# A change to a kernel

A Trainium2 kernel in Tile for eight cores. Each change is traced through the code before it is run; then its result is given, and at the end why.

## The inputs

From the reference program:

~~~python
D_MODEL = 1024
BATCH = 1
SEQ = 1024
DEPTH = 1
GRID_W = 64
CTX_LEN = 256
MIX_WIDTH = D_MODEL
POOL_WIDTH = MIX_WIDTH // 2
S5_WIDTH = MIX_WIDTH - POOL_WIDTH
POOL_WINDOWS = (2, 4, 8, 16)
N_POOL_GROUPS = len(POOL_WINDOWS)
POOL_CH = POOL_WIDTH // N_POOL_GROUPS
S5_GROUP = 16
S5_GROUPS = S5_WIDTH // S5_GROUP
S5_STATE = 64
D_FF = 2816
N_MOD = 9
EPS = 1e-6
DT_MIN = 1e-3
DT_MAX = 1e-1
kernel_name = "hybrid_pool_s5_macaron_dit_layer"
_drawn_inputs = setup_float32
def setup_float32(seed: int = 0) -> dict:
    key = jax.random.key(0)
    ks = jax.random.split(key, 24)
    f32 = jnp.float32
    D, F, G, P = D_MODEL, D_FF, S5_GROUPS, S5_STATE
    nrm = lambda k, shape, s: jax.random.normal(k, shape, f32) * s
    n_idx = jnp.arange(P, dtype=f32)
    log_dt = jax.random.uniform(ks[14], (DEPTH, 2, G), f32, math.log(DT_MIN), math.log(DT_MAX))
    return {
        "x": nrm(ks[0], (BATCH, SEQ, D), 1.0),
        "c": nrm(ks[1], (BATCH, D), 1.0),
        "ctx": nrm(ks[2], (BATCH, CTX_LEN, D), 1.0),
        "c_ctx": nrm(ks[3], (D,), 1.0),
        "norm_g": 1.0 + nrm(ks[4], (DEPTH, 3, D), 0.02),
        "w_ada": nrm(ks[5], (DEPTH, D, N_MOD * D), 0.5 * D ** -0.5),
        "b_ada": nrm(ks[6], (DEPTH, N_MOD * D), 0.01),
        "ffn_w1": nrm(ks[7], (DEPTH, 2, D, F), D ** -0.5),
        "ffn_w3": nrm(ks[8], (DEPTH, 2, D, F), D ** -0.5),
        "ffn_w2": nrm(ks[9], (DEPTH, 2, F, D), F ** -0.5),
        "w_in": nrm(ks[10], (DEPTH, D, MIX_WIDTH), D ** -0.5),
        "pool_w": nrm(ks[11], (DEPTH, N_POOL_GROUPS, POOL_CH, POOL_CH), POOL_CH ** -0.5),
        "pool_scale": 1.0 + nrm(ks[12], (DEPTH, POOL_WIDTH), 0.02),
        "s5_a_re": -0.5 + nrm(ks[13], (DEPTH, 2, G, P), 0.01),
        "s5_a_im": math.pi * n_idx + nrm(ks[15], (DEPTH, 2, G, P), 0.01),
        "s5_log_dt": log_dt,
        "s5_b_re": nrm(ks[16], (DEPTH, G, P, S5_GROUP), (2.0 * S5_GROUP) ** -0.5),
        "s5_b_im": nrm(ks[17], (DEPTH, G, P, S5_GROUP), (2.0 * S5_GROUP) ** -0.5),
        "s5_c_re": nrm(ks[18], (DEPTH, 2, G, S5_GROUP, P), (2.0 * P) ** -0.5),
        "s5_c_im": nrm(ks[19], (DEPTH, 2, G, S5_GROUP, P), (2.0 * P) ** -0.5),
        "s5_d": nrm(ks[20], (DEPTH, S5_WIDTH), 1.0),
        "s5_w_glu": nrm(ks[21], (DEPTH, S5_WIDTH, S5_WIDTH), S5_WIDTH ** -0.5),
        "w_out": nrm(ks[22], (DEPTH, MIX_WIDTH, D), MIX_WIDTH ** -0.5),
        "final_g": 1.0 + nrm(ks[23], (D,), 0.02),
    }
def setup_float32(seed=0):
    import zlib
    import numpy as np
    out = dict(_drawn_inputs(seed))
    spreads = {}
    factors = {'ctx': 64.0,
     'c_ctx': 64.0,
     'norm_g': 8.0,
     'b_ada': 5.814,
     'pool_scale': 70.92,
     's5_a_re': 64.0,
     's5_a_im': 51.872,
     's5_log_dt': 63.64,
     's5_b_re': 64.0,
     's5_b_im': 64.0,
     's5_c_re': 64.0,
     's5_c_im': 64.0,
     'final_g': 25.312,
     's5_d': 3.399,
     's5_w_glu': 4.553}
    for name, (base, spread) in spreads.items():
        noise = np.random.default_rng([zlib.crc32(name.encode()), seed]).standard_normal(out[name].shape)
        drawn = base * np.exp(spread * noise) if base else spread * noise
        out[name] = __import__('jax').numpy.asarray(drawn.astype(out[name].dtype))
    for name, factor in factors.items():
        out[name] = (out[name] * factor).astype(out[name].dtype)
    return out
def setup_inputs():
    return {k: jnp.asarray(v).astype(jnp.bfloat16) for k, v in setup_float32(0).items()}
~~~

## The kernel

This version passes the check below. Parts that the changes do not touch are left out, as marked.

~~~python
import math
import numpy as np
import ml_dtypes
from concourse import mybir
import concourse.bass as bass
from concourse.replica_groups import PhysicalAddress, get_dma_mask_from_physical, logical_to_physical_core_id
AF = mybir.ActivationFunctionType
ALU = mybir.AluOpType
AX = mybir.AxisListType
BF = mybir.dt.bfloat16
F32 = mybir.dt.float32
G = [list(range(8))]
ALL8 = ("core_a", "core_b", "hbm")
MAGIC = 12582912.0
TWO_PI = 6.283184
EPS = 1e-6
UP = [(0, 256), (256, 384), (640, 384), (1024, 384)]
DN = [(0, 2), (2, 3), (5, 3), (8, 3)]
def input_shard_spec():
    return {
        "x": (None, ALL8[:2], None),
        "ctx": (None, ALL8[:2], None),
# ... lines 23 to 37 left out
def _win(n, w):
    lo = w // 2
    hi = w - 1 - lo
    m = np.zeros((n, n))
    for t in range(n):
        a, b = max(t - lo, 0), min(t + hi + 1, n)
        m[t, a:b] = 1.0 / (b - a)
    return m
def _pool_table():
    t = np.zeros((4, 128, 192), np.float32)
    for k, w in enumerate((2, 4, 8, 16)):
        wr, wc = _win(16, w), _win(64, w)
        for p in range(128):
            for R in range(8):
                t[k, p, R * 16:R * 16 + 16] = wr[:, 2 * R + p // 64]
            t[k, p, 128:192] = wc[:, p % 64]
    return t.reshape(512, 192)
def _bc(ap, axis, n):
    ap = ap.unsqueeze(axis)
    shape = list(ap.shape)
    shape[axis] = n
    return ap.to_broadcast(shape)
def kernel(tc, ins, outs):
    nc = tc.nc
    out = outs[0]
    V, S, P, T = nc.vector, nc.scalar, nc.gpsimd, nc.tensor
    ET = mybir.EngineType
    def mask_to(src_phys, dst_phys):
        return get_dma_mask_from_physical(src_phys, dst_phys)
    def ppair(cc, out_ap, in_ap, sem):
        n = 0
        for arm in tc.SwitchCoreId([ET.Pool], n=128):
            me = arm.logical
            peer = me - me % 8 + ((me % 8) ^ 1)
            pp = logical_to_physical_core_id(peer, arm.node_id_4, trn_type="TRN2")
            pa = PhysicalAddress.from_phys(pp)
            mask = mask_to(arm.pa.phys, pp)
            n = bin(mask).count("1")
            cc.remote_dma(out_ap, in_ap, remote_sem=sem, pid=pa.pnc, routing_id=pa.rid, dma_engine_mask=mask)
        return n
    stream_no = [0]
    def stream():
        stream_no[0] += 1
        return "s%d" % stream_no[0]
    def pair_send(dst, src):
        with tc.collective(replica_groups=G, shared_outs=[dst], sems=1, stream=stream()) as cc:
            (recv,) = cc.sems
            n = ppair(cc, dst, src, recv)
            cc.wait_inc(recv, n, acquire=[dst])
    def all_gather(dst, src):
        with tc.collective(replica_groups=G, shared_outs=[dst], sems=1, stream=stream()) as cc:
            (recv,) = cc.sems
            cc.remote_dma_broadcast_einops(dst, src, remote_sem=recv, repeat="R p f -> S p R f")
            cc.wait_inc(recv, 16, acquire=[dst])
    def all_to_all(dst, src):
        with tc.collective(replica_groups=G, shared_outs=[dst], sems=1, stream=stream()) as cc:
            (recv,) = cc.sems
            cc.remote_dma_broadcast_einops(dst, src, remote_sem=recv, rearrange="R p S f -> S p R f")
            cc.wait_inc(recv, 16, acquire=[dst])
    ident_d = nc.inline_tensor(np.eye(128).astype(ml_dtypes.bfloat16), name="ident_c")
    pool_d = nc.inline_tensor(_pool_table(), name="pool_c")
    steps = np.concatenate([np.arange(17), np.arange(80)]).astype(np.float32)
    steps_d = nc.inline_tensor(np.tile(steps, (128, 1)), name="steps_c")
    with tc.sbuf_pool(name="sb", bufs=1) as sb, tc.psum_pool(name="ps", bufs=2) as ps, \
            tc.manual_schedule(engines={ET.PE, ET.Activation, ET.DVE, ET.SP}):
        def t_(shape, dt, name, tag=None):
            return sb.tile(shape, dt, name=name, tag=tag or name)
        cnt = [0]
        def p_(tag, shape=(128, 512), dt=F32):
            cnt[0] += 1
            return ps.tile(list(shape), dt, name="p%s%d" % (tag, cnt[0]), tag=tag)
        def act_set(n):
            S.preload_act_table_set(n)
        SILU, GELU = "silu_and_others", "gelu_apprx_tanh_and_others"
        def rsqrt_(o, i, e=EPS, eng=V):
            eng.tensor_scalar(out=o, in0=i, scalar1=e, scalar2=None, op0=ALU.add)
            P.tensor_tensor(out=o, in0=o, in1=mhalf[:].to_broadcast(list(o.shape)), op=ALU.pow)
        def dep(a, b):
            tc.add_manual_dep(a.ins, b.ins.name, mybir.DependencyInfo(mybir.DependencyClass.Sync, mybir.DependencyReason.DATA), reason="pace")
        wq = []
        def ld(o, i, after=None, depth=2):
            d = nc.sync.dma_start(out=o, in_=i)
            if len(wq) >= depth:
                dep(d, wq[-depth])
            if after is not None:
                dep(d, after)
            wq.append(d)
        def rows(ap, o, n):
            return ap.rearrange("(k p) f -> p k f", p=128)[:, o:o + n, :]
        def cols(ap, o, n):
            return ap.rearrange("(k p) f -> p k f", p=128)[:, :, o:o + n]
        def w2_slice(w2p, m):
            for i, (o, n) in enumerate(DN[:len(w2p)]):
                if o <= m < o + n:
                    return w2p[i][:, m - o, :]
        act_set(SILU)
        ident = t_([128, 128], BF, "ident")
        vecs = t_([100, 128], BF, "vecs")
        vec2 = t_([68, 128], BF, "vec2")
# ... lines 137 to 140 left out
        x_ctx = t_([64, 1024], BF, "x_ctx")
        steps_t = t_([128, 97], F32, "steps_t")
        ptab = t_([128, 192], F32, "ptab")
        b_re = t_([128, 2, 16], BF, "b_re")
# ... lines 145 to 150 left out
        D = nc.sync.dma_start
# ... lines 152 to 157 left out
        S.dma_start(out=x_own[:], in_=ins["x"][0, bass.ds(ja * 128, 128), :])
        S.dma_start(out=x_oth[:], in_=ins["x"][0, bass.ds((1 - ja) * 128, 128), :])
        pid = nc.sync.partition_id()
        jj = pid % 2
        D(out=x_ctx[0:32, :], in_=ins["ctx"][0, bass.ds(jj * 32, 32), :])
        D(out=x_ctx[32:64, :], in_=ins["ctx"][0, bass.ds((1 - jj) * 32, 32), :])
        D(out=vecs[0:72, :], in_=ins["b_ada"][0].rearrange("(r p) -> r p", p=128))
        D(out=vecs[72:96, :], in_=ins["norm_g"][0].rearrange("a (r p) -> (a r) p", p=128))
        D(out=vecs[96:100, :], in_=ins["pool_scale"][0].rearrange("(r p) -> r p", p=128))
        P.memset(vec2[:], 0.0)
        D(out=vec2[0:4, :], in_=ins["s5_a_re"][0].rearrange("d (q g) p -> (d q) (g p)", g=2))
        D(out=vec2[4:8, :], in_=ins["s5_a_im"][0].rearrange("d (q g) p -> (d q) (g p)", g=2))
        D(out=vec2[32:34, 0:32], in_=ins["s5_d"][0].rearrange("(a c) -> a c", a=2))
        D(out=vec2[64:68, 0:2], in_=ins["s5_log_dt"][0].rearrange("d (q g) -> (d q) g", g=2))
        def late_small():
            D(out=steps_t[:], in_=steps_d[:, :])
            D(out=b_re[:], in_=ins["s5_b_re"][0].rearrange("(q g) p c -> (g p) q c", g=2))
            D(out=b_im[:], in_=ins["s5_b_im"][0].rearrange("(q g) p c -> (g p) q c", g=2))
            yield
            for ri, nm in enumerate(("s5_c_re", "s5_c_im")):
                for h in range(4):
                    r0 = ri * 64 + h * 16
                    D(out=crow[r0:r0 + 16, :].rearrange("c (g p) -> c g p", g=2),
                      in_=ins[nm][0, h // 2, 2 * (h % 2):2 * (h % 2) + 2].rearrange("g c p -> c g p"))
                    if h % 2:
                        yield
            D(out=ptab[:], in_=pool_d[bass.ds((pid // 2) * 128, 128), :])
        Xt = t_([128, 2, 2, 2, 16, 2, 16], BF, "Xt")
        Yt = t_([128, 2, 2, 2, 17, 2, 16], BF, "Yt")
        P.memset(Xt[:], 0.0)
        P.memset(Yt[:], 0.0)
        halfpi = t_([128, 1], F32, "halfpi")
        ones = t_([128, 128], BF, "ones")
        ss = t_([128, 3], F32, "ss")
        V.memset(halfpi[:], math.pi / 2)
        V.memset(ones[:], 1.0 / 1024)
        V.memset(ss[:], 1.0)
        enat = t_([128, 17], F32, "enat")
        V.memset(enat[:], math.e)
        mhalf = t_([128, 1], F32, "mhalf")
        V.memset(mhalf[:], -0.5)
        sc = t_([128, 2], BF, "sc")
        S.activation(out=sc[:], in_=ccol[:], func=AF.Silu)
        vt = t_([128, 114], F32, "vt")
        mod = t_([128, 72, 2], F32, "mod")
        red, parts = [], []
        def ada_part(c0, n, nm):
            pp = p_("c", (128, n, 2))
            for i in range(n):
                T.matmul(pp[:, i, :], wada[:, (c0 + i) * 128:(c0 + i + 1) * 128], sc[:], start=True, stop=True)
            part = t_([128, n * 2], F32, "part" + nm)
            parts.append(V.tensor_copy(part[:], pp[:].rearrange("p a b -> p (a b)")))
            every = t_([128, 8, n * 2], F32, "every" + nm)
            all_gather(every[:], part[:])
            def fin():
                red.append(V.tensor_reduce(out=mod[:, c0:c0 + n, :].rearrange("p a b -> p (a b)"), in_=every[:].rearrange("p r x -> p x r"), axis=AX.X, op=ALU.add))
                V.tensor_add(mod[:, c0:c0 + n, :], mod[:, c0:c0 + n, :], _bc(vt[:, c0:c0 + n], 2, 2))
            return fin
        fin1 = ada_part(0, 16, "1")
        ld(wA[0][:], cols(ins["ffn_w1"][0, 0], *UP[0]), parts[0])
        ld(wB[0][:], cols(ins["ffn_w3"][0, 0], *UP[0]))
        junk = t_([128, 1024], BF, "junk")
        junk2 = t_([128, 1024], BF, "junk2")
        rs = t_([128, 3], F32, "rs")
        S.activation(out=junk[:], in_=x_own[:], func=AF.Square, scale=1.0 / 32, accum_out=ss[:, 0:1])
        rsqrt_(rs[:, 0:1], ss[:, 0:1], eng=P)
        V.scalar_tensor_tensor(out=junk2[:], in0=x_oth[:], scalar=1.0 / 1024, in1=x_oth[:], op0=ALU.mult, op1=ALU.mult, accum_out=ss[:, 1:2])
        rsqrt_(rs[:, 1:2], ss[:, 1:2], eng=P)
        S.activation(out=junk[0:64, :], in_=x_ctx[:], func=AF.Square, scale=1.0 / 32, accum_out=ss[0:64, 2:3])
        P.tensor_scalar(out=rs[0:64, 2:3], in0=ss[0:64, 2:3], scalar1=EPS, scalar2=None, op0=ALU.add)
        P.tensor_tensor(out=rs[0:64, 2:3], in0=rs[0:64, 2:3], in1=mhalf[0:64, :], op=ALU.pow)
        xn_own = t_([128, 1024], BF, "xn_own")
        xn_oth = t_([128, 1024], BF, "xn_oth")
# ... lines 231 to 237 left out
        V.tensor_scalar(out=xn_own[:], in0=x_own[:], scalar1=rs[:, 0:1], scalar2=None, op0=ALU.mult)
        V.tensor_scalar(out=xn_oth[:], in0=x_oth[:], scalar1=rs[:, 1:2], scalar2=None, op0=ALU.mult)
        V.tensor_scalar(out=xn_ctx[:], in0=x_ctx[:], scalar1=rs[0:64, 2:3], scalar2=None, op0=ALU.mult)
# ... lines 241 to 267 left out
        A1 = t_([128, 8, 2], F32, "A1")
        V.scalar_tensor_tensor(out=A1[:], in0=mod[:, 8:16, :], scalar=1.0, in1=_bc(vt[:, 72:80], 2, 2), op0=ALU.add, op1=ALU.mult)
        hT = t_([128, 8, 320], BF, "hT")
        for k in range(8):
# ... lines 272 to 274 left out
            for o, i, x in ((lat_o, lat_i, 0), (ctx_o, ctx_i, 1)):
                if k in (1, 3, 6):
                    S.activation(out=o, in_=i, func=AF.Identity, scale=A1[:, k, x:x + 1], bias=mod[:, k, x:x + 1])
                else:
                    V.tensor_scalar(out=o, in0=i, scalar1=A1[:, k, x:x + 1], scalar2=mod[:, k, x:x + 1], op0=ALU.mult, op1=ALU.add)
        xT = t_([128, 8, 160], F32, "xT")
        BT = t_([128, 2, 2, 2, 4, 128], BF, "BT")
# ... lines 282 to 287 left out
        dg = t_([128, 2, 128], BF, "dg")
        def xs_(ri, d, q, a, n):
            return Xt[:, ri, d, q, a:a + n].rearrange("p t g c -> p (t g c)")
        def ys_(ri, d, q, a, n):
            return Yt[:, ri, d, q, a:a + n].rearrange("p t g c -> p (t g c)")
        def s5_tables():
            for q in range(1, 4):
                V.tensor_copy(vec2[32:34, 32 * q:32 * q + 32], vec2[32:34, 0:32])
            ldc = t_([68, 2], BF, "ldc")
            V.tensor_copy(ldc[64:68, :], vec2[64:68, 0:2])
            V.tensor_copy(vec2[64:68, :].rearrange("r (g p) -> r g p", g=2), _bc(ldc[64:68, :], 2, 64))
            yield
            v2_ps = p_("d", (128, 68), BF)
            T.transpose(v2_ps[:], vec2[:], ident[0:68, 0:68])
            V.tensor_copy(vt[:, 100:108], v2_ps[:, 0:8])
            V.tensor_copy(vt[:, 108:110], v2_ps[:, 32:34])
            V.tensor_copy(vt[:, 110:114], v2_ps[:, 64:68])
            S.copy(xT[:, :, 0:128], tr_own[:])
            S.copy(xT[:, :, 128:160], tr_ctx[:])
            dt = t_([128, 4], F32, "dt")
            P.tensor_tensor(out=dt[:], in0=enat[:, 0:4], in1=vt[:, 110:114], op=ALU.pow)
            ar, ai = vt[:, 100:104], vt[:, 104:108]
            rho = t_([128, 4], F32, "rho")
            V.tensor_mul(rho[:], ar, dt[:])
            en = t_([128, 4, 17], F32, "en")
            V.tensor_tensor(out=en[:], in0=_bc(rho[:], 2, 17), in1=_bc(steps_t[:, 0:17], 1, 4), op=ALU.mult)
            P.tensor_tensor(out=en[:], in0=_bc(enat[:], 1, 4), in1=en[:], op=ALU.pow)
            un = t_([128, 4], F32, "un")
            V.scalar_tensor_tensor(out=un[:], in0=ai, scalar=1.0 / (2 * math.pi), in1=dt[:], op0=ALU.mult, op1=ALU.mult)
            rnd = t_([128, 4], F32, "rnd")
            def frac(u, r):
                V.tensor_scalar(out=r, in0=u, scalar1=MAGIC, scalar2=MAGIC, op0=ALU.add, op1=ALU.subtract)
                V.tensor_sub(u, u, r)
            frac(un[:], rnd[:])
            phi = t_([128, 4], F32, "phi")
            V.tensor_scalar(out=phi[:], in0=un[:], scalar1=16.0, scalar2=None, op0=ALU.mult)
            frac(phi[:], rnd[:])
            yield
            ang = t_([128, 4, 97], F32, "ang", "xn_own")
            r2 = t_([128, 4, 97], F32, "r2", "xn_oth")
            V.tensor_tensor(out=ang[:, :, 0:17], in0=_bc(un[:], 2, 17), in1=_bc(steps_t[:, 0:17], 1, 4), op=ALU.mult)
            V.tensor_tensor(out=ang[:, :, 17:97], in0=_bc(phi[:], 2, 80), in1=_bc(steps_t[:, 17:97], 1, 4), op=ALU.mult)
            frac(ang[:], r2[:])
            sn = t_([128, 4, 97], F32, "sn", "xn_ctx")
            S.activation(out=sn[:], in_=ang[:], func=AF.Sin, scale=TWO_PI)
            V.scalar_tensor_tensor(out=r2[:], in0=ang[:], scalar=-1.0, in1=ang[:], op0=ALU.mult, op1=ALU.max)
            cs = t_([128, 4, 97], F32, "cs", "junk2")
            S.activation(out=cs[:], in_=r2[:], func=AF.Sin, scale=-TWO_PI, bias=halfpi[:])
            yield
            pr = t_([128, 4, 17], F32, "pr")
            pi = t_([128, 4, 17], F32, "pi")
            V.tensor_mul(pr[:], en[:], cs[:, :, 0:17])
            V.tensor_mul(pi[:], en[:], sn[:, :, 0:17])
            den = t_([128, 4], F32, "den")
            d2 = t_([128, 4], F32, "d2")
            nr = t_([128, 4], F32, "nr")
            cr = t_([128, 4], F32, "cr")
            ci = t_([128, 4], F32, "ci")
            V.tensor_mul(den[:], ar, ar)
            V.tensor_mul(d2[:], ai, ai)
            V.tensor_add(den[:], den[:], d2[:])
            V.reciprocal(out=den[:], in_=den[:])
            V.tensor_scalar(out=nr[:], in0=pr[:, :, 1], scalar1=-1.0, scalar2=None, op0=ALU.add)
            ni = pi[:, :, 1]
            V.tensor_mul(cr[:], nr[:], ar)
            V.tensor_mul(d2[:], ni, ai)
            V.tensor_add(cr[:], cr[:], d2[:])
            V.tensor_mul(cr[:], cr[:], den[:])
            V.tensor_mul(ci[:], ni, ar)
            V.tensor_mul(d2[:], nr[:], ai)
            V.tensor_sub(ci[:], ci[:], d2[:])
            V.tensor_mul(ci[:], ci[:], den[:])
            bb = t_([128, 2, 2, 2, 16], F32, "bb")
            tb = t_([128, 2, 16], F32, "tb")
            for d in range(2):
                crd = _bc(cr[:, 2 * d:2 * d + 2], 2, 16)
                cid = _bc(ci[:, 2 * d:2 * d + 2], 2, 16)
                V.tensor_mul(bb[:, 0, d], b_re[:], crd)
                V.tensor_mul(tb[:], b_im[:], cid)
# ... lines 367 to 371 left out
            def outer(dst, dst_ri, d, pw_r, pw_i, v_r, v_i, n, op):
                e = (dst_ri + 2 * d) % 2
                t1 = t_([128, 2, 17, 16], F32, "t1_%d%d%d" % (n, d, dst_ri), ("x_own", "t1b")[e])
                t2 = t_([128, 2, 17, 16], F32, "t2_%d%d%d" % (n, d, dst_ri), ("x_oth", "t2b")[e])
                V.tensor_tensor(out=t1[:, :, 0:n, :], in0=_bc(pw_r, 3, 16), in1=_bc(v_r, 2, n), op=ALU.mult)
                V.tensor_tensor(out=t2[:, :, 0:n, :], in0=_bc(pw_i, 3, 16), in1=_bc(v_i, 2, n), op=ALU.mult)
                for g, eng in ((1, P), (0, V)):
                    h = slice(64 * g, 64 * g + 64)
                    for q in range(2):
                        eng.tensor_tensor(out=dst[h, dst_ri, d, q, :, g, :], in0=t1[h, q, 0:n, :], in1=t2[h, q, 0:n, :], op=op)
            for d in range(2):
                dd = slice(2 * d, 2 * d + 2)
                xr = pr[:, dd, 15::-1] if d == 0 else pr[:, dd, 0:16]
                xi = pi[:, dd, 15::-1] if d == 0 else pi[:, dd, 0:16]
                outer(Xt, 0, d, xr, xi, bb[:, 0, d], bb[:, 1, d], 16, ALU.subtract)
                yield
                outer(Xt, 1, d, xr, xi, bb[:, 1, d], bb[:, 0, d], 16, ALU.add)
                yield
            cT_ps = p_("c", (128, 128), BF)
# ... lines 391 to 397 left out
            V.tensor_scalar(out=rsn[:, 1], in0=sn[:, :, 17:97], scalar1=-1.0, scalar2=None, op0=ALU.mult)
            V.tensor_copy(coef[:], _bc(en[:, :, 16], 2, 80))
            V.memset(coef[:, :, 0:1], 0.0)
            for q in range(2):
                V.tensor_scalar(out=dg[:, q, :], in0=ident[:], scalar1=vt[:, 108 + q:109 + q], scalar2=None, op0=ALU.mult)
            yield
            for d in range(2):
                dd = slice(2 * d, 2 * d + 2)
                yr = pr[:, dd, 0:17] if d == 0 else pr[:, dd, 16::-1]
                yi = pi[:, dd, 0:17] if d == 0 else pi[:, dd, 16::-1]
                outer(Yt, 0, d, yr, yi, cT[:, 0, d], cT[:, 1, d], 17, ALU.subtract)
                yield
                outer(Yt, 1, d, yr, yi, cTi[:, d], cTn[:, d], 17, ALU.add)
                yield
        def s5_bt(d, q):
            bp = p_("c", (128, 8, 128), BF)
            for ri in range(2):
                for s in range(4):
                    T.transpose(bp[:, ri * 4 + s, :], Xt[:, ri, d, q, 4 * s:4 * s + 4].rearrange("p t g c -> p (t g c)"), ident[:])
            S.copy(BT[:, d, q].rearrange("p r s m -> p (r s) m"), bp[:])
        def s5_m(q):
# ... lines 419 to 432 left out
        def pool_tables():
            for R in range(8):
                for h in range(2):
                    P.tensor_tensor(out=w2_slice(pt, R)[:, 512 * h:512 * h + 512].rearrange("p (r c) -> p r c", c=64),
                                        in0=_bc(ptab[:, R * 16 + 8 * h:R * 16 + 8 * h + 8], 2, 64), in1=_bc(ptab[:, 128:192], 1, 8), op=ALU.mult)
        tabs = s5_tables()
        next(tabs)
        def up(w1p, w3p, rhs, n, act, cb=None, hold=None):
            for i, (o, wd) in enumerate(UP):
                for mm in range(wd // 128):
# ... lines 443 to 445 left out
                    for k in range(8):
                        T.matmul(p1[:, 0:n], w1p[i][:, k, mm * 128:(mm + 1) * 128], rhs[:, k, :], start=(k == 0), stop=(k == 7))
                    for k in range(8):
                        T.matmul(p3[:, 0:n], w3p[i][:, k, mm * 128:(mm + 1) * 128], rhs[:, k, :], start=(k == 0), stop=(k == 7))
                    sg = sb.tile([128, 320], BF, name="sg%d" % cnt[0], tag="sg%d" % (m % 2))
                    S.activation(out=sg[:, 0:n], in_=p1[:, 0:n], func=AF.Silu)
                    mi = V.tensor_mul(act[:, m, :], sg[:, 0:n], p3[:, 0:n])
                    if hold is not None:
                        hold.append(mi)
                    if cb:
                        cb(m)
        fin2 = []
        def cb(m):
            next(tabs, 1)
            if m in (6, 7):
                s5_bt(0, m - 6)
            if m in (9, 10):
                s5_bt(1, m - 9)
            if m == 9:
                fin2.append(ada_part(16, 56, "2"))
        act1 = t_([128, 11, 320], BF, "act1", "act")
        up(wA, wB, hT[:], 320, act1[:], cb)
        for _ in tabs:
            pass
        pool_tables()
        act_set(GELU)
        wout = [t_([128, n, 1024], BF, "wout%d" % i, "wB%d" % i) for i, (o, n) in enumerate(DN[:3])]
        wglu = t_([128, 4, 512], BF, "wglu", "wB3")
        w3b = [t_([128, 8, n], BF, "w3b%d" % i, "wA%d" % i) for i, (o, n) in enumerate(UP)]
        poolw = t_([128, 4, 128], BF, "poolw")
        fgb = t_([128, 1024], BF, "fgb")
        win = t_([128, 8, 1024], BF, "win", "wada")
        for o, n in DN[:3]:
            ld(win[:, o:o + n, :], rows(ins["w_in"][0], o, n))
        ld(poolw[:], ins["pool_w"][0].rearrange("k c d -> c k d"))
        ld(fgb[:], ins["final_g"][0:1024].partition_broadcast(128))
        for i in range(3):
            ld(wout[i][:], rows(ins["w_out"][0], *DN[i]))
        ld(wglu[:], ins["s5_w_glu"][0].rearrange("(k p) f -> p k f", p=128))
        for i in range(4):
            ld(w3b[i][:], cols(ins["ffn_w3"][0, 1], *UP[i]))
        GR = [(0, 3), (3, 3), (6, 2)]
        snd = t_([128, 8, 160], BF, "snd")
        rcv = t_([128, 8, 160], BF, "rcv", "every2")
        A2 = t_([128, 8, 2], F32, "A2")
        A3 = t_([128, 8], F32, "A3")
        g1 = t_([128, 8, 2], F32, "g1")
        g3 = t_([128, 8], F32, "g3")
        xs = t_([128, 8, 162], BF, "xs")
        xa2 = t_([128, 8, 129], BF, "xa2", "xn_oth")
        gb = t_([128, 16], BF, "gb")
        gbc = t_([128, 1024], BF, "gbc")
        g5bc = t_([128, 1024], BF, "g5bc", "xn_ctx")
        for gi, (o, n) in enumerate(GR):
# ... lines 500 to 504 left out
            if gi == 0:
                fin2[0]()
                V.tensor_scalar(out=g1[:], in0=mod[:, 16:24, :], scalar1=0.5, scalar2=None, op0=ALU.mult)
                V.scalar_tensor_tensor(out=A2[:], in0=mod[:, 32:40, :], scalar=1.0, in1=_bc(vt[:, 80:88], 2, 2), op0=ALU.add, op1=ALU.mult)
                V.scalar_tensor_tensor(out=A3[:], in0=mod[:, 56:64, 0], scalar=1.0, in1=vt[:, 88:96], op0=ALU.add, op1=ALU.mult)
                V.tensor_scalar(out=g3[:], in0=mod[:, 64:72, 0], scalar1=0.5, scalar2=None, op0=ALU.mult)
# ... lines 511 to 518 left out
        for gt in range(2):
            for h in range(2):
                gp = p_("c")
                for k in range(4):
                    T.matmul(gp[:, 128 * k:128 * k + 128], gb[:, 8 * gt + 4 * h + k:8 * gt + 4 * h + k + 1].to_broadcast([128, 128]), ident[:], start=(k == 0), stop=(k == 3))
                S.copy((g5bc, gbc)[gt][:, 512 * h:512 * h + 512], gp[:])
        x1 = t_([128, 8, 160], F32, "x1", "hT")
        sq = t_([128, 8, 160], BF, "sq")
        wi = [p_("a", (128, 3, 162)), p_("a", (128, 3, 162)), p_("b", (128, 3, 162))]
        sp = p_("b", (128, 160))
        def w_in_step(k):
            for sl in range(8):
                o = wi[sl // 3]
                T.matmul(o[0:64, sl % 3, :], win[:, k, 512 + sl * 64:512 + sl * 64 + 64], xs[:, k, :], start=(k == 0 and sl % 3 == 0), stop=(k == 7 and sl in (2, 5, 7)), tile_position=(0, 0))
                T.matmul(o[64:128, sl % 3, :], win[:, k, sl * 64:sl * 64 + 64], xs[:, k, :], start=(k == 0 and sl % 3 == 0), stop=(k == 7 and sl in (2, 5, 7)), tile_position=(0, 64))
        LC = ((0, 128, 0), (128, 160, 1))
# ... lines 535 to 537 left out
        for k in range(8):
            for a, b, x in LC:
                V.scalar_tensor_tensor(out=xT[:, k, a:b], in0=rcv[:, k, a:b], scalar=g1[:, k, x:x + 1], in1=xT[:, k, a:b], op0=ALU.mult, op1=ALU.add)
                S.activation(out=xA[:, k % 2, a:b], in_=xT[:, k, a:b], func=AF.Copy, scale=A2[:, k, x:x + 1])
            pd = p_("cd"[k % 2], (128, 160))
            for m in range(11):
                T.matmul(pd[:], w2_slice(w2a, m)[:, k * 128:(k + 1) * 128], act1[:, m, 0:160], start=(m == 0), stop=(m == 10))
            def mk_x1():
                for a, b, x in LC:
                    V.scalar_tensor_tensor(out=x1[:, k, a:b], in0=pd[:, a:b], scalar=g1[:, k, x:x + 1], in1=xT[:, k, a:b], op0=ALU.mult, op1=ALU.add)
            if k == 7:
                mk_x1()
            for a, b, x in LC:
                V.scalar_tensor_tensor(out=xs[:, k, a:b], in0=pd[:, a:b], scalar=gA[:, k, x:x + 1], in1=xA[:, k % 2, a:b], op0=ALU.mult, op1=ALU.add)
            if k < 7:
                mk_x1()
            S.activation(out=sq[:, k, :], in_=x1[:, k, :], func=AF.Square)
            if k >= 1:
                w_in_step(k - 1)
        for k in range(8):
            T.matmul(sp[:], ones[:], sq[:, k, :], start=(k == 0), stop=(k == 7))
        w_in_step(7)
        w1b = [t_([128, 8, n], BF, "w1b%d" % i, "wC%d" % i) for i, (o, n) in enumerate(UP)]
        rbc = t_([128, 162], F32, "rbc")
        V.memset(rbc[:, 160:162], 1.0)
        rsqrt_(rbc[:, 0:160], sp[:])
        pay = t_([128, 8, 162], BF, "pay", "snd")
        for i, (o, n) in enumerate(GR):
            V.tensor_tensor(out=pay[:, o:o + n, :], in0=wi[i][:, 0:n, :], in1=_bc(rbc[:], 1, n), op=ALU.mult)
        rx = t_([128, 8, 162], BF, "rx", "every2")
        all_to_all(rx[:], pay[:])
        s5_m(0)
        s5_m(1)
        nid = t_([128, 128], BF, "nid")
        V.tensor_scalar(out=nid[:], in0=ident[:], scalar1=-1.0, scalar2=None, op0=ALU.mult)
        idh = t_([128, 128], BF, "idh")
        V.tensor_scalar(out=idh[:], in0=ident[:], scalar1=0.5, scalar2=None, op0=ALU.mult)
        for k in range(4):
            V.tensor_mul(w2_slice(wout, k), w2_slice(wout, k), g5bc[:])
        mixb = t_([128, 3328], BF, "mixb", "act")
        u4 = mixb[:, 0:768].rearrange("p (a b) -> p a b", a=2)
        prx = mixb[:, 768:1280].rearrange("p (a b) -> p a b", a=8)
        ry_t = mixb[:, 1280:1792].rearrange("p (a b) -> p a b", a=8)
        yz = mixb[:, 1792:2816].rearrange("p (a b) -> p a b", a=8)
        st = mixb[:, 2816:3328].rearrange("p (r a b) -> p r a b", r=2, a=4)
        ub = t_([128, 2, 2], F32, "ub")
        ups = [p_("a"), p_("a")]
        for q in range(2):
            for qq in range(4):
                T.matmul(ups[q][32 * qq:32 * qq + 32, 0:320], ident[0:64, q * 32:q * 32 + 32], rx[0:64, :, qq:160:4], start=True, stop=True, tile_position=(0, 32 * qq))
            for qq in range(4):
                T.matmul(ups[q][32 * qq:32 * qq + 32, 320:322], ident[0:64, q * 32:q * 32 + 32], rx[0:64, 0, 160:162], start=True, stop=True, tile_position=(0, 32 * qq))
        ubc = [V.tensor_copy(ub[:, q, :], ups[q][:, 320:322]) for q in range(2)]
        for q in range(2):
# ... lines 592 to 594 left out
            else:
                S.activation(out=u4[:, q, 64:320].rearrange("p (r m) -> p r m", m=32), in_=uv[:, :, 0:32], func=AF.Identity, bias=ub[:, q, 0:1])
            V.tensor_scalar(out=u4[:, q, 0:64].rearrange("p (r m) -> p r m", m=8), in0=uv[:, :, 32:40], scalar1=ub[:, q, 1:2], scalar2=None, op0=ALU.add)
        for q in range(2):
# ... lines 599 to 633 left out
        for d in range(2):
# ... lines 635 to 637 left out
            cf = coef[:, dd, :].rearrange("p a b -> p (a b)")
            cc_ = _bc(rc[:, dd, :], 1, 2)
            V.tensor_mul(pa1[:], w[:], cc_)
            V.tensor_mul(pb1[:], w[:, 1::-1], rsn[:, :, dd, :])
# ... lines 642 to 657 left out
        for q in range(2):
            S.activation(out=yg[:, :, q, :], in_=y[q][:].rearrange("p (s m) -> p s m", m=32), func=AF.Gelu_apprx_tanh)
        late = t_([128, 3, 512], BF, "late", "Yt")
        ry = ry_t.rearrange("p r (a m) -> p r a m", a=2)
        all_to_all(ry_t, yg[:].rearrange("p r a m -> p r (a m)"))
# ... lines 663 to 673 left out
        def wo(k, dc):
            return w2_slice(wout, k)[:, dc * 128:(dc + 1) * 128]
        for dc in range(8):
            T.matmul(mix[dc // 2][:, dc % 2, :], ident[:], x1b[:, dc, :], start=(dc % 2 == 0), stop=False)
        for dc in range(8):
            for k in range(4):
                T.matmul(mix[dc // 2][:, dc % 2, :], wo(k, dc), yz[:, k, :], start=False, stop=False)
        yh_ps = p_("a", (128, 4, 128))
        ryv = ry.rearrange("p (j r) a m -> p r a j m", r=2)
        for qq in range(4):
            for r2 in range(2):
                for q in range(2):
                    b0 = (r2 * 2 + q) * 32
                    T.matmul(yh_ps[b0:b0 + 32, :, qq:128:4], idh[:, 32 * qq:32 * qq + 32], ryv[:, r2, q], start=True, stop=True, tile_position=(0, b0))
        V.tensor_copy(yh[:, 0:2], yh_ps[:, 0:2])
        yhc = S.copy(yh[:, 2:4], yh_ps[:, 2:4])
        ld(w1b[3][:], cols(ins["ffn_w1"][0, 1], *UP[3]), yhc)
        for i in range(2):
            ld(w2b[i][:], rows(ins["ffn_w2"][0, 1], *DN[i]))
        gl = [p_("b", (128, 2, 128)), p_("b", (128, 2, 128))]
        for j in range(4):
            for k in range(4):
                T.matmul(gl[j // 2][:, j % 2, :], wglu[:, k, j * 128:(j + 1) * 128], yh[:, k, :], start=(k == 0), stop=(k == 3))
            if j % 2:
                jj2 = slice(j - 1, j + 1)
                S.activation(out=th[:, jj2], in_=gl[j // 2][:], func=AF.Tanh)
                V.scalar_tensor_tensor(out=yz[:, 4 + j - 1:4 + j + 1, :], in0=th[:, jj2], scalar=1.0, in1=yh[:, jj2], op0=ALU.add, op1=ALU.mult)
        act_set(SILU)
        x2b = t_([128, 8, 128], BF, "x2b", "xn_own")
        for dc in range(8):
            for k in range(4, 8):
                T.matmul(mix[dc // 2][:, dc % 2, :], wo(k, dc), yz[:, k, :], start=False, stop=(k == 7 and dc % 2 == 1))
            if dc % 2:
                for k in (dc - 1, dc):
                    V.tensor_scalar(out=xa2[:, k, 0:128], in0=mix[k // 2][:, k % 2, :], scalar1=A3[:, k:k + 1], scalar2=None, op0=ALU.mult)
                S.activation(out=sq[:, dc - 1:dc + 1, 0:128], in_=mix[dc // 2][:], func=AF.Square)
        for i in range(4):
            V.tensor_copy(x2b[:, 2 * i:2 * i + 2, :], mix[i][:])
        rb2 = t_([128, 129], F32, "rb2")
        rbo = t_([128, 129], F32, "rbo")
        V.memset(rb2[:, 128:129], 1.0)
        xa2o = t_([128, 8, 129], BF, "xa2o", "xn_ctx")
        def rstd2():
            sp2 = p_("a", (128, 128))
            for k in range(8):
                T.matmul(sp2[:], ones[:], sq[:, k, 0:128], start=(k == 0), stop=(k == 7))
            rsqrt_(rb2[:, 0:128], sp2[:])
            with tc.collective(replica_groups=G, shared_outs=[xa2o[:], rbo[:]], sems=2, stream=stream()) as cc:
                sa, sbm = cc.sems
                n = ppair(cc, xa2o[:], xa2[:], sa)
                cc.wait_inc(sa, n, acquire=[xa2o[:]])
                n = ppair(cc, rbo[:], rb2[:], sbm)
                cc.wait_inc(sbm, n, acquire=[rbo[:]])
        fin = t_([128, 2, 7, 512], BF, "fin", "wada")
        P.memset(fin[:], 0.0)
        act2 = t_([128, 2, 11, 128], BF, "act2", "act")
        xb = t_([128, 2048], F32, "xb", "BT")
        xtail = t_([128, 2, 512], F32, "xtail", "Xt")
        for i in range(5):
            P.tensor_mul(w2_slice(w2b, i), w2_slice(w2b, i), gbc[:])
        hold = []
        def up2(rhs, rb, act, mid=None, cb=None):
            for i, (o, wd) in enumerate(UP):
                for mm in range(wd // 128):
                    m = o // 128 + mm
                    p1 = p_("a")
                    p3 = p_("b")
                    for k in range(8):
                        T.matmul(p1[:, 0:129], w1b[i][:, k, mm * 128:(mm + 1) * 128], rhs[:, k, :], start=(k == 0), stop=(k == 7))
                    if m == 0 and mid:
                        mid()
                    for k in range(8):
                        T.matmul(p3[:, 0:129], w3b[i][:, k, mm * 128:(mm + 1) * 128], rhs[:, k, :], start=(k == 0), stop=(k == 7))
                    sg = sb.tile([128, 320], BF, name="sg%d" % cnt[0], tag="sg%d" % (m % 2))
                    at = xb[:, 258 * (m % 2):258 * (m % 2) + 129]
                    ut = xb[:, 258 * (m % 2) + 129:258 * (m % 2) + 258]
                    V.tensor_mul(at, p1[:, 0:129], rb)
                    S.activation(out=sg[:, 0:128], in_=at[:, 0:128], func=AF.Silu, bias=at[:, 128:129])
                    V.tensor_mul(ut, p3[:, 0:129], rb)
                    hold.append(V.scalar_tensor_tensor(out=act[:, m, :], in0=ut[:, 0:128], scalar=ut[:, 128:129], in1=sg[:, 0:128], op0=ALU.add, op1=ALU.mult))
                    if cb:
                        cb(m)
        def cb3(m):
            if m == 0:
                for i in range(2, 4):
                    ld(w2b[i][:], rows(ins["ffn_w2"][0, 1], *DN[i]), hold[11])
                for i in (9, 10):
                    P.tensor_mul(w2_slice(w2b, i), w2_slice(w2b, i), gbc[:])
            if m in (5, 6, 7, 8):
                V.tensor_mul(w2_slice(w2b, m), w2_slice(w2b, m), gbc[:])
        up2(xa2[:], rb2[:], act2[:, 0], rstd2)
        up2(xa2o[:], rbo[:], act2[:, 1], None, cb3)
        snd2 = t_([128, 1024], BF, "snd2", "x_oth")
        rcv2 = t_([128, 1024], BF, "rcv2", "x_ctx")
        for h in range(2):
            pd = p_("c")
            for m in range(11):
                T.matmul(pd[:], act2[:, 1, m, :], w2_slice(w2b, m)[:, 512 * h:512 * h + 512], start=(m == 0), stop=(m == 10))
            if h:
                S.copy(snd2[:, 512:1024], pd[:])
            else:
                V.tensor_copy(snd2[:, 0:512], pd[:])
        pair_send(rcv2[:], snd2[:])
        s3 = t_([128, 2], F32, "s3")
        e3 = t_([128, 1], F32, "e3")
        jk2 = xb[:, 1024:2048]
        for h in range(2):
            hs = slice(512 * h, 512 * h + 512)
            pd = p_("d")
            for m in range(11):
                T.matmul(pd[:], act2[:, 0, m, :], w2_slice(w2b, m)[:, hs], start=(m == 0), stop=False)
            for k in range(4):
                T.matmul(pd[:, 128 * k:128 * k + 128], x2b[:, 4 * h + k, :], ident[:], start=False, stop=False)
            T.matmul(pd[:], ident[:], rcv2[:, hs], start=False, stop=True)
            S.activation(out=jk2[:, hs], in_=pd[:], func=AF.Square, scale=1.0 / 32, accum_out=s3[:, h:h + 1])
            V.tensor_mul(xtail[:, h], pd[:], fgb[:, hs])
            if h == 0:
                V.tensor_scalar(out=e3[:], in0=s3[:, 0:1], scalar1=EPS, scalar2=None, op0=ALU.add)
        ms = t_([128, 1], F32, "ms")
        rsqrt_(ms[:], s3[:, 1:2], e3[:])
        o_t = t_([128, 1024], BF, "o_t", "x_own")
        V.tensor_scalar(out=o_t[:, 0:512], in0=xtail[:, 0], scalar1=ms[:, 0:1], scalar2=None, op0=ALU.mult)
        S.activation(out=o_t[:, 512:1024], in_=xtail[:, 1], func=AF.Copy, scale=ms[:, 0:1])
        with tc.collective(replica_groups=G, shared_outs=[fin[:]], sems=2, stream=stream()) as cc:
            sems = cc.sems
            for arm in tc.SwitchCoreId([mybir.EngineType.Pool], n=128):
                me = arm.logical
                rank = me % 8
                if rank:
                    pp = logical_to_physical_core_id(me - rank, arm.node_id_4, trn_type="TRN2")
                    pa = PhysicalAddress.from_phys(pp)
                    mask = get_dma_mask_from_physical(arm.pa.phys, pp)
                    for h in range(2):
                        hs = slice(512 * h, 512 * h + 512)
                        cc.remote_dma(fin[:, h, rank - 1, :], o_t[:, hs], remote_sem=sems[h], pid=pa.pnc, routing_id=pa.rid, dma_engine_mask=mask)
                else:
                    cc.wait_entry_barrier(synchronizes=[fin[:]])
                    for h in range(2):
                        n = 0
                        for o in range(1, 8):
                            src = logical_to_physical_core_id(me + o, arm.node_id_4, trn_type="TRN2")
                            n += bin(get_dma_mask_from_physical(src, arm.pa.phys)).count("1")
                        cc.wait_inc(sems[h], n, acquire=[fin[:, h]])
        for h in range(2):
            hs = slice(512 * h, 512 * h + 512)
            nc.sync.dma_start(out=out[0, 0:128, hs], in_=o_t[:, hs])
        for h in range(2):
            hs = slice(512 * h, 512 * h + 512)
            nc.sync.dma_start(out=out[0, 128:1024, hs].rearrange("(r p) d -> p r d", p=128), in_=fin[:, h])
~~~

## The check

Each version is built for the chip and then run in the instruction-level simulator with its race detector on. The run must end, and the outputs must be finite and agree with the reference within bounds. A version can fail by a data race, a semaphore race, a deadlock, NaN or inf, wrong values, a read of memory that it has not written, or a refusal by the build. The simulator fills memory that was never written with NaN and refuses most reads of bytes that still belong to an earlier tile. Tile gives a tile its slot at its first write; tiles of one tag take their slots in the order in which the code first writes them, while other ready work may be reordered; a deadlock over slots is found when the kernel is built.

## Change 1, to the kernel above

~~~diff
--- before.py
+++ after.py
@@ -108,7 +108,7 @@
             return ps.tile(list(shape), dt, name="p%s%d" % (tag, cnt[0]), tag=tag)
         def act_set(n):
             S.preload_act_table_set(n)
-        SILU, GELU = "silu_and_others", "gelu_apprx_tanh_and_others"
+        LNEXP, SILU, GELU = "natural_log_exp_and_others", "silu_and_others", "gelu_apprx_tanh_and_others"
         def rsqrt_(o, i, e=EPS, eng=V):
             eng.tensor_scalar(out=o, in0=i, scalar1=e, scalar2=None, op0=ALU.add)
             P.tensor_tensor(out=o, in0=o, in1=mhalf[:].to_broadcast(list(o.shape)), op=ALU.pow)
@@ -184,14 +184,16 @@
             D(out=ptab[:], in_=pool_d[bass.ds((pid // 2) * 128, 128), :])
         Xt = t_([128, 2, 2, 2, 16, 2, 16], BF, "Xt")
         Yt = t_([128, 2, 2, 2, 17, 2, 16], BF, "Yt")
-        P.memset(Xt[:], 0.0)
-        P.memset(Yt[:], 0.0)
+        V.memset(Xt[:], 0.0)
+        V.memset(Yt[:], 0.0)
         halfpi = t_([128, 1], F32, "halfpi")
         ones = t_([128, 128], BF, "ones")
         ss = t_([128, 3], F32, "ss")
         V.memset(halfpi[:], math.pi / 2)
         V.memset(ones[:], 1.0 / 1024)
         V.memset(ss[:], 1.0)
+        eps = t_([128, 1], F32, "eps")
+        V.memset(eps[:], EPS)
         enat = t_([128, 17], F32, "enat")
         V.memset(enat[:], math.e)
         mhalf = t_([128, 1], F32, "mhalf")
@@ -310,8 +312,8 @@
             rho = t_([128, 4], F32, "rho")
             V.tensor_mul(rho[:], ar, dt[:])
             en = t_([128, 4, 17], F32, "en")
-            V.tensor_tensor(out=en[:], in0=_bc(rho[:], 2, 17), in1=_bc(steps_t[:, 0:17], 1, 4), op=ALU.mult)
-            P.tensor_tensor(out=en[:], in0=_bc(enat[:], 1, 4), in1=en[:], op=ALU.pow)
+            V.memset(en[:, :, 0], 1.0)
+            P.tensor_tensor(out=en[:, :, 1], in0=enat[:, 0:4], in1=rho[:], op=ALU.pow)
             un = t_([128, 4], F32, "un")
             V.scalar_tensor_tensor(out=un[:], in0=ai, scalar=1.0 / (2 * math.pi), in1=dt[:], op0=ALU.mult, op1=ALU.mult)
             rnd = t_([128, 4], F32, "rnd")
@@ -319,6 +321,8 @@
                 V.tensor_scalar(out=r, in0=u, scalar1=MAGIC, scalar2=MAGIC, op0=ALU.add, op1=ALU.subtract)
                 V.tensor_sub(u, u, r)
             frac(un[:], rnd[:])
+            def en_pow(n):
+                V.tensor_tensor(out=en[:, :, n + 1:2 * n + 1], in0=en[:, :, 1:n + 1], in1=en[:, :, n:n + 1].to_broadcast([128, 4, n]), op=ALU.mult)
             phi = t_([128, 4], F32, "phi")
             V.tensor_scalar(out=phi[:], in0=un[:], scalar1=16.0, scalar2=None, op0=ALU.mult)
             frac(phi[:], rnd[:])
@@ -327,13 +331,17 @@
             r2 = t_([128, 4, 97], F32, "r2", "xn_oth")
             V.tensor_tensor(out=ang[:, :, 0:17], in0=_bc(un[:], 2, 17), in1=_bc(steps_t[:, 0:17], 1, 4), op=ALU.mult)
             V.tensor_tensor(out=ang[:, :, 17:97], in0=_bc(phi[:], 2, 80), in1=_bc(steps_t[:, 17:97], 1, 4), op=ALU.mult)
+            en_pow(1)
             frac(ang[:], r2[:])
+            en_pow(2)
             sn = t_([128, 4, 97], F32, "sn", "xn_ctx")
             S.activation(out=sn[:], in_=ang[:], func=AF.Sin, scale=TWO_PI)
             V.scalar_tensor_tensor(out=r2[:], in0=ang[:], scalar=-1.0, in1=ang[:], op0=ALU.mult, op1=ALU.max)
             cs = t_([128, 4, 97], F32, "cs", "junk2")
             S.activation(out=cs[:], in_=r2[:], func=AF.Sin, scale=-TWO_PI, bias=halfpi[:])
             yield
+            en_pow(4)
+            en_pow(8)
             pr = t_([128, 4, 17], F32, "pr")
             pi = t_([128, 4, 17], F32, "pi")
             V.tensor_mul(pr[:], en[:], cs[:, :, 0:17])
@@ -468,7 +476,7 @@
         for _ in tabs:
             pass
         pool_tables()
-        act_set(GELU)
+        act_set(LNEXP)
         wout = [t_([128, n, 1024], BF, "wout%d" % i, "wB%d" % i) for i, (o, n) in enumerate(DN[:3])]
         wglu = t_([128, 4, 512], BF, "wglu", "wB3")
         w3b = [t_([128, 8, n], BF, "w3b%d" % i, "wA%d" % i) for i, (o, n) in enumerate(UP)]
@@ -560,7 +568,9 @@
         w1b = [t_([128, 8, n], BF, "w1b%d" % i, "wC%d" % i) for i, (o, n) in enumerate(UP)]
         rbc = t_([128, 162], F32, "rbc")
         V.memset(rbc[:, 160:162], 1.0)
-        rsqrt_(rbc[:, 0:160], sp[:])
+        S.activation(out=rbc[:, 0:160], in_=sp[:], func=AF.Ln, bias=eps[:])
+        S.activation(out=rbc[:, 0:160], in_=rbc[:, 0:160], func=AF.Exp, scale=-0.5)
+        act_set(GELU)
         pay = t_([128, 8, 162], BF, "pay", "snd")
         for i, (o, n) in enumerate(GR):
             V.tensor_tensor(out=pay[:, o:o + n, :], in0=wi[i][:, 0:n, :], in1=_bc(rbc[:], 1, n), op=ALU.mult)
@@ -698,7 +708,7 @@
                 jj2 = slice(j - 1, j + 1)
                 S.activation(out=th[:, jj2], in_=gl[j // 2][:], func=AF.Tanh)
                 V.scalar_tensor_tensor(out=yz[:, 4 + j - 1:4 + j + 1, :], in0=th[:, jj2], scalar=1.0, in1=yh[:, jj2], op0=ALU.add, op1=ALU.mult)
-        act_set(SILU)
+        act_set(LNEXP)
         x2b = t_([128, 8, 128], BF, "x2b", "xn_own")
         for dc in range(8):
             for k in range(4, 8):
@@ -717,7 +727,9 @@
             sp2 = p_("a", (128, 128))
             for k in range(8):
                 T.matmul(sp2[:], ones[:], sq[:, k, 0:128], start=(k == 0), stop=(k == 7))
-            rsqrt_(rb2[:, 0:128], sp2[:])
+            S.activation(out=rb2[:, 0:128], in_=sp2[:], func=AF.Ln, bias=eps[:])
+            S.activation(out=rb2[:, 0:128], in_=rb2[:, 0:128], func=AF.Exp, scale=-0.5)
+            act_set(SILU)
             with tc.collective(replica_groups=G, shared_outs=[xa2o[:], rbo[:]], sems=2, stream=stream()) as cc:
                 sa, sbm = cc.sems
                 n = ppair(cc, xa2o[:], xa2[:], sa)
@@ -725,7 +737,6 @@
                 n = ppair(cc, rbo[:], rb2[:], sbm)
                 cc.wait_inc(sbm, n, acquire=[rbo[:]])
         fin = t_([128, 2, 7, 512], BF, "fin", "wada")
-        P.memset(fin[:], 0.0)
         act2 = t_([128, 2, 11, 128], BF, "act2", "act")
         xb = t_([128, 2048], F32, "xb", "BT")
         xtail = t_([128, 2, 512], F32, "xtail", "Xt")
@@ -763,6 +774,7 @@
                 V.tensor_mul(w2_slice(w2b, m), w2_slice(w2b, m), gbc[:])
         up2(xa2[:], rb2[:], act2[:, 0], rstd2)
         up2(xa2o[:], rbo[:], act2[:, 1], None, cb3)
+        act_set(LNEXP)
         snd2 = t_([128, 1024], BF, "snd2", "x_oth")
         rcv2 = t_([128, 1024], BF, "rcv2", "x_ctx")
         for h in range(2):
@@ -790,7 +802,8 @@
             if h == 0:
                 V.tensor_scalar(out=e3[:], in0=s3[:, 0:1], scalar1=EPS, scalar2=None, op0=ALU.add)
         ms = t_([128, 1], F32, "ms")
-        rsqrt_(ms[:], s3[:, 1:2], e3[:])
+        S.activation(out=ms[:], in_=s3[:, 1:2], func=AF.Ln, bias=e3[:])
+        S.activation(out=ms[:], in_=ms[:], func=AF.Exp, scale=-0.5)
         o_t = t_([128, 1024], BF, "o_t", "x_own")
         V.tensor_scalar(out=o_t[:, 0:512], in0=xtail[:, 0], scalar1=ms[:, 0:1], scalar2=None, op0=ALU.mult)
         S.activation(out=o_t[:, 512:1024], in_=xtail[:, 1], func=AF.Copy, scale=ms[:, 0:1])
~~~

### Trace

**Step 1. The diff, hunk by hunk.**
- `act_set` names: a third string, `LNEXP`, is added; no buffer.
- `Xt`, `Yt`: the zeroing memsets move from Pool to Vector. A new `eps` tile [128,1] F32 with its own tag.
- `en`: one full pow over [128,4,17] becomes a memset of column 0, a pow into column 1, and doublings `en_pow(1,2,4,8)`.
- `act_set(GELU)` after `pool_tables()` becomes `act_set(LNEXP)`; GELU moves below the `rbc` computation.
- `rbc`: Vector add and Pool pow become Ln and Exp on Scalar, reading PSUM `sp`.
- Late `act_set(SILU)` becomes LNEXP; SILU moves into `rstd2`.
- `rb2`: Ln and Exp on Scalar, reading `sp2` (tag "a").
- `P.memset(fin[:], 0.0)` is removed. `fin` is [128,2,7,512] BF, tag "wada".
- LNEXP is loaded after the second `up2`; `ms` becomes Ln and Exp with bias `e3`.

**Step 2. Xt, Yt and eps.** Does anyone use these before the Vector write? Readers and partial writers of `Xt` and `Yt` sit in `outer`, called from `s5_tables`, later in program order. Tile orders the write after the memset. Pool's `outer` half (`g` = 1) now has a cross-engine predecessor instead of a Pool one, which becomes a generated semaphore. `V.memset(eps[:], EPS)` precedes all Ln reads, and an SBUF memset is legal on Vector. `eps` is 4 bytes per partition, so space is not at issue. Settled.

**Step 3. The doublings of en.** Are all 17 columns written before `pr` reads them? `V.memset(en[:, :, 0], 1.0)` gives column 0. Pool writes column 1 as e^rho; `enat[:, 0:4]` and `rho` are both [128,4]. Then:
- n=1: out 2:3, in0 1:2, in1 column 1 broadcast over 1, giving column 2.
- n=2: out 3:5, in0 1:3, in1 column 2, giving columns 3 and 4.
- n=4: out 5:9, in0 1:5, in1 column 4.
- n=8: out 9:17, in0 1:9, in1 column 8.

The union is 0..16 and no output overlaps its inputs. `V.tensor_mul(pr[:], en[:], ...)` follows `en_pow(8)`, and `coef` reads column 16 later still. Could the values differ? Column k is the k-th power of e^rho, as the old pow with steps 0..16 intended. With `s5_log_dt` scaled by 63.64, the logs lie around -440 to -146, so `dt` underflows and `rho` is zero in magnitude; every column is 1 either way. `s5_tables` is partly left out, but the printed `en` lines are complete for these columns. The arithmetic agrees.

**Step 4. The first normalisation.** Is rbc the same quantity? Ln(`sp` + EPS), then Exp with scale -0.5, gives (sp+EPS)^-0.5. The Trainium skill's ScalarE page has the activation form `func(scale*in + bias)` and one set holding both exp and ln. `sp` is a mean of squares, positive; Ln is finite with the bias. Scalar may read PSUM. Columns 160:162 come from `V.memset(rbc[:, 160:162], 1.0)`, disjoint from 0:160. Exp is in place on the same engine, and Tile supplies the wait that a same-engine read-after-write may need. `pay` on Vector reads `rbc` after Exp. Between LNEXP and GELU, the printed Scalar work is Copy, Identity-like operations and Square; the skill lists copy and identity as present in every set. `GELU` is restored before `Gelu_apprx_tanh`. No fault.

**Step 5. rb2 and the sets around it.** Can moving `act_set(SILU)` stall a queue? `rstd2` is called at `m == 0`, after the `p1` matmuls. Scalar order: Square of `sq`, Ln, Exp, SILU preload, then Silu. Vector order: `V.tensor_mul(at, p1, rb)` waits for Exp, and Exp waits only for the eight `sp2` matmuls. Those need `sq`, written earlier. `sp2` takes the second "a" slot while `p1` holds the first. The next "a" tile, `p1` at m=1, needs one of the two slots freed, `sp2`'s by Ln or the m=0 one by `at`, and neither waits on anything later. No cycle. Column 128 of `rb2` keeps its own memset. The second LNEXP follows the last Silu in program order.

**Step 6. ms.** Is the bias ready? `e3` is written at h=0 as s3[:,0]+EPS; `s3[:, 1:2]` is the h=1 accumulator. ln(s3_1+e3)·(-0.5) then exp equals the old pow. `e3` is [128,1] F32, a legal pointer bias. Closed by the `if h == 0` line.

**Step 7. fin without its memset.** Who writes `fin` now, on each core? The only writes are `cc.remote_dma(fin[:, h, rank - 1, :], o_t[:, hs], ...)`, issued by ranks 1..7 to `me - rank`, which is rank 0. Rank 1 fills index 0, rank 4 index 3, rank 7 index 6, for h=0 and 1. Rank 0 thus receives 2×7×512 elements, the whole tile, and both `wait_inc` lines acquire it.

On ranks 1 to 7, no `remote_dma` targets their own `fin`. Their arm has no `wait_inc` either. Is the reader restricted to rank 0? The last loop is `nc.sync.dma_start(out=out[0, 128:1024, hs]..., in_=fin[:, h])`, outside the `SwitchCoreId` block, so every core issues it. On rank 3, for instance, the DMA reads 7×512 elements of `fin[:, 0]` that nothing has written under that name.

**Step 8. What lies there.** `fin` uses tag "wada" with bufs=1. Before it the slot held `wada` and then `win` ([128,8,1024] BF, 16384 bytes per partition). `fin` takes 14336 bytes, inside `win`'s loaded range. On ranks 1..7 the bytes therefore still carry `win` weights, another tile's data. The check refuses such a read; were the bytes treated as fresh, they would be NaN. Could `shared_outs=[fin[:]]` count as a write? It may give the tile its slot and order it against `win`'s readers, but it moves no bytes on those seven cores. The removed memset was the only local write. The question ends in a fault.

**Step 9. Side effects of the removal on rank 0.** Can remote data land on `win` while it is still read? The collective's declared output stands for that ordering, and `win`'s matmuls ended long before. Nothing further there.

**Step 10. Weighing.** The Ln/Exp replacements, the doublings and the moved memsets hold. The one fault is the unconditional output read of `fin` on ranks 1 to 7, certain on every schedule. The forecast is a refused read of bytes that still belong to `win`; the doubt is whether the declared shared output is taken as covering those bytes.

Verdict before the run: it reads memory that it has not written, or goes out of bounds (chance of passing: 27 in 100).

### Result

The version read memory that it had not written, or went out of bounds.

~~~text
concourse.bass_interp.WorkerFailure: Worker process crashed during simulation: 3 (exit code 1), 4 (exit code 1), 5 (exit code 1)
Worker 3 raised RuntimeError: Attempt to read data for sbuf tensor fin_2075 (id: 173) accessed memory that's potentially conflicting with
- win_846 (line 104, id: 125)
(The other workers' errors are in this exception's `raised`, and on stderr.)
~~~

## Trying a fix

Steps 7 and 8 found this fault. Worker 3's fin_2075 is the `fin` tile that only rank 0 receives into, and win_846 is `win`, the earlier "wada" tile whose bytes the output DMA reads. Workers 4 and 5 failed too; their texts are not printed.

~~~diff
--- before.py
+++ after.py
@@ -738,4 +738,5 @@
                 cc.wait_inc(sbm, n, acquire=[rbo[:]])
         fin = t_([128, 2, 7, 512], BF, "fin", "wada")
+        P.memset(fin[:], 0.0)
         act2 = t_([128, 2, 11, 128], BF, "act2", "act")
         xb = t_([128, 2048], F32, "xb", "BT")
~~~

The memset gives `fin` its slot after the uses of `win` and writes all 2×7×512 elements on every core, so ranks 1 to 7 send out zeros as before. Rank 0's received data stays ordered by the collective on `fin[:]`. No space is added, and Pool held this line in the passing kernel. What remains is a fault hidden behind the crash, in the Ln and Exp values or their table sets. Chance of passing: 90 in 100.

The patched version passed the check.

The run confirms that a local write of `fin` on every rank suffices; it was not run on a chip. The patch cures the read, since each rank now writes `fin` first. It gives up one part of the change, the removal of this Pool memset. Rank 0 needs no zeros, because the sends fill its whole tile; a memset on ranks 1 to 7 alone was not tried. No run tested the other hunks one by one.

## Why change 1 failed

The deciding rule is stated with the check: most reads of bytes that still belong to an earlier tile are refused, the output DMA's among them. Before the change, `P.memset(fin[:], 0.0)` was the local write that made the unconditional read defined on every core. On ranks 1 to 7 its zeros add no useful data.

A chip (not run) would copy stale `win` bytes into rows 128 onward on ranks 1 to 7. The passing kernel puts zeros there and passes, so likely those rows are not used, and only the checker objects.

The trace in hindsight. The forecast was right, by the right cause; steps 7 and 8 decided it.

Step 2 is false in "Readers and partial writers of `Xt` and `Yt` sit in `outer`": `outer` reads `t1` and `t2` and only writes `Xt` and `Yt`; a printed reader of `Xt` is `s5_bt`.

Step 5 is false in "The second LNEXP follows the last Silu": it is the third of three `act_set(LNEXP)` calls that does.

Step 4 rested on a guess that Square belongs to the Ln/Exp set; the Trainium skill lists relu, copy, identity and abs as filler.

The result settles step 10's doubt: listing `fin` in `shared_outs` does not count as writing its bytes.

To carry over. When a memset of a collective's destination is removed, check on each rank whether anything else writes that tile before an unconditional read, above all when only one rank receives and the tile reuses another tile's slot.
